# A change to a kernel

A Trainium2 kernel in raw Bass. Each change is traced through the code before it is run; then its result is given, and at the end why.

## The inputs

From the reference program:

~~~python
D_MODEL = 1024
BATCH = 1
SEQ = 512
DEPTH = 2
N_HEADS = 16
N_KV_HEADS = 2
HEAD_DIM = 64
GROUP = N_HEADS // N_KV_HEADS
ROT_DIM = HEAD_DIM // 4
ROPE_THETA = 500000.0
WINDOW = 128
BLOCK = 128
CONV_CH = D_MODEL // 2
CONV_WIDTH = 31
D_FF = -(-(8 * D_MODEL) // (3 * 256)) * 256
EPS = 1e-6
Q_W = N_HEADS * HEAD_DIM
KV_W = N_KV_HEADS * HEAD_DIM
IN_W = Q_W + 2 * KV_W + 2 * CONV_CH + 2 * D_MODEL
SPLITS = tuple(int(s) for s in np.cumsum([Q_W, KV_W, KV_W, CONV_CH, CONV_CH, D_MODEL])[:])
DEPTH_2 = 1
EXPAND = 2
D_MIX = EXPAND * D_MODEL
D_SSD = D_MIX // 2
D_SB = D_MIX - D_SSD
N_SSD_HEADS = D_SSD // HEAD_DIM
N_SB_HEADS = D_SB // HEAD_DIM
SSD_GROUPS = 2
SSD_STATE = 128
CONV_WIDTH_2 = 4
D_CONV = D_SSD + 2 * SSD_GROUPS * SSD_STATE
SSD_CHUNK = 128
SB_BLOCK = 128
D_FF_2 = -(-8 * D_MODEL // (3 * 256)) * 256
N_MOD = 6
IN_SPLITS = [int(s) for s in np.cumsum([D_SSD, D_CONV, N_SSD_HEADS, D_SB, D_SB])]
D_IN_PROJ = IN_SPLITS[-1] + D_SB
def setup_inputs(seed=0):
    out = dict(first_inputs(seed))
    for name, value in second_inputs(seed + 1).items():
        if name != "x":
            out[name + "_2"] = value
    return out
def setup_inputs(seed=0):
    import zlib
    import numpy as np
    out = dict(_drawn_inputs(seed))
    spreads = {}
    factors = {'norm_mix': 4.391,
     'q_norm': 8.0,
     'k_norm': 8.0,
     'sinks': 8.0,
     'conv_b': 2.93,
     'conv_ln_g': 5.027,
     'conv_ln_b': 5.571,
     'norm_ffn': 2.827,
     'b_ada_2': 5.878,
     'norm1_w_2': 8.0,
     'conv_b_2': 64.0,
     'd_skip_2': 200.0,
     'ssd_norm_w_2': 173.07,
     'q_norm_w_2': 80.627,
     'k_norm_w_2': 86.918,
     'norm2_w_2': 22.727}
    for name, (base, spread) in spreads.items():
        noise = np.random.default_rng([zlib.crc32(name.encode()), seed]).standard_normal(out[name].shape)
        drawn = base * np.exp(spread * noise) if base else spread * noise
        out[name] = __import__('jax').numpy.asarray(drawn.astype(out[name].dtype))
    for name, factor in factors.items():
        out[name] = (out[name] * factor).astype(out[name].dtype)
    return out
~~~

## The kernel

This version passes the check below. Parts that the changes do not touch are left out, as marked.

~~~python
import concourse.bass as bass
from concourse import mybir
from contextlib import ExitStack
F32, F32R, BF16, I32 = mybir.dt.float32, mybir.dt.float32r, mybir.dt.bfloat16, mybir.dt.int32
ACT, ALU = mybir.ActivationFunctionType, mybir.AluOpType
AX = mybir.AxisListType
P, T, D = 128, 512, 1024
KT = D // P
BLK = T // P
DEPTH = 2
HD, NH = 64, 16
FT = 22
# ... lines 13 to 22 left out
    at, out = 0, {}
# ... lines 24 to 27 left out
LAYER_PARAMS, LAYER_COLS = columns([("norm_mix", KT), ("norm_ffn", KT), ("qk_gain", 9), ("sink", NH),
# ... lines 29 to 34 left out
CONSTS, N_CONSTS = columns([("ident", P), ("ones", P), ("halves", 64), ("later", P), ("keep", P), ("swap", P),
                            ("cos", T), ("sin", T)])
def build(nc, x_t, stream, ada, params, consts, masks, out_t):
    ctx = ExitStack()
    with ctx:
        def sb(name, shape, dt=F32, on=ctx):
            return on.enter_context(nc.sbuf_tensor(name, shape, dt))
        def stage(name):
            return ctx.enter_context(nc.semaphore(name))
# ... lines 44 to 56 left out
        win_mask, diag_mask = sb("win_mask", [P, 2 * 2 * P], BF16), sb("diag_mask", [P, P], BF16)
        ident_bf = sb("ident_bf", [P, P], BF16)
# ... lines 59 to 64 left out
        neg_sink = sb("neg_sink", [P, NH])
        row_max, neg_max, sink_arg = sb("row_max", [P, 2, 4]), sb("neg_max", [P, 2, 4]), sb("sink_arg", [P, 2, 4])
        touched = row_max[:, 1, 0:1]
        den, sink_exp, rden = sb("den", [P, 2, 4]), sb("sink_exp", [P, 2, 4]), sb("rden", [P, 2, 4])
# ... lines 69 to 76 stand in the diff
            conv = sb("conv", [P, CT, T], F32, region)
            q_floor, k_root, k_rstd = (sb(n, [P, w], F32, region) for n, w in (("q_floor", BLK), ("k_root", 2 * BLK), ("k_rstd", 2 * BLK)))
            q_root, q_scale, q_minus = (sb(n, [P, BLK * NH], F32, region) for n in ("q_root", "q_scale", "q_minus"))
# ... lines 80 to 88 left out
        with ExitStack() as region:
# ... lines 90 to 94 left out
            with ExitStack() as before_heads:
# ... lines 96 to 99 left out
                to_end, whole = sb("to_end", [P, BLK, NH], F32, before_heads), sb("whole", [P, BLK, NH], F32, before_heads)
            sb("under_v2", [P, BLK, D], F32, region)
            acs_t = sb("acs_t", [P, T], F32, region)
            dt_acs = sb("dt_acs", [P, 2, BLK, NH], F32, region)
# ... lines 104 to 117 left out
        bank = ctx.enter_context(nc.psum_tensor("bank", [P, 8, T], F32))
# ... lines 119 to 123 left out
        part_at = [slice(SB_FIRST, SB_ALL), slice(0, SB_FIRST)]
# ... lines 125 to 142 left out
        lin_free = stage("lin_free")
        k_wide, k_spread, rows_scaled, turned_rows = (stage(n) for n in ("k_wide", "k_spread", "rows_scaled", "turned_rows"))
# ... lines 145 to 151 stand in the diff
        merged, mh_ready, ml_ready = stage("merged"), stage("mh_ready"), stage("ml_ready")
        ffn_silu, ffn_act, ah_ready, al_ready = (stage(n) for n in ("ffn_silu", "ffn_act", "ah_ready", "al_ready"))
# ... lines 154 to 174 left out
        square_sums = stage("square_sums")
        sum_ready = stage("sum_ready")
# ... lines 177 to 183 stand in the diff
        ssd_added = stage("ssd_added")
        def par_l(l, name, j=0, n=1):
# ... lines 186 to 193 left out
        ident, ones, swap, halves = cst_of("ident"), cst_of("ones"), cst_of("swap"), cst_of("halves")
        cos, sin = cst_of("cos"), cst_of("sin")
        minus_later, keep = cst_of("later"), cst_of("keep")
        minus_ones, head_blocks = keep, swap
        SQ_MIX, SQ_QK, SQ_LN, SQ_FFN, SQ_LAYER = 0, 8, 17, 21, 29
        M_U, M_K, M_KSPREAD, M_V, M_VT, M_GU, M_LAYER = 0, 8, 12, 18, 19, 21, 65
# ... lines 200 to 204 left out
        EARLY_GATES, AHEAD = 2, 2
# ... lines 206 to 220 left out
        PAIRS = NH // 2
# ... lines 222 to 230 left out
        pick = block_sum[:, 0:NH]
# ... lines 232 to 240 left out
        END_AT = 2 * BLK * NH
        acc_of = lambda i: bank[:, 4 + i % 3, :]
        half_cols = [slice(0, T // 2), slice(T // 2, T)]
# ... lines 244 to 249 left out
        RSTD_AT = END_AT + BLK * NH
# ... lines 251 to 254 left out
        def rotary(t, first, n):
            at = slice(R_AT + first, R_AT + first + n)
# ... lines 257 to 262 stand in the diff
            sp.dma_start(raw[:, 0, :], stream[0]).then_inc(raw_in[0], 16)
            sp.dma_start(par[:, 0:KT], params[:, 0:KT]).then_inc(norm_in, 16)
# ... lines 265 to 268 left out
            first = CONSTS["keep"][0]
# ... lines 270 to 320 left out
        def _(pool):
            def rest(c, slot, raw_slot):
                pool.wait_ge(hi_ready, c + 1)
                nc.gpsimd.tensor_tensor(wl[:, slot, :], raw[:, raw_slot, :], wh[:, slot, :].bitcast(F32),
                                        ALU.subtract).then_inc(lo_ready, 1)
# ... lines 326 to 364 left out
            def ssd_rest(t):
                pool.wait_ge(ssdh_ready, t + 1)
                nc.gpsimd.tensor_tensor(sl_[:, t, :], z[:, t, :], sh_[:, t, :].bitcast(F32), ALU.subtract).then_inc(ssdl_ready, 1)
# ... lines 368 to 373 left out
            def square_rest(i):
                item = SB + S_HEADS + i
                pool.wait_ge(sq_ready, item + 1)
                nc.gpsimd.tensor_tensor(square_lo[:, i % 2, :], tmp[:, item % 2, :], square_hi[:, i % 2, :].bitcast(F32), ALU.subtract).then_inc(square_split, 1)
# ... lines 378 to 395 left out
            def soft_rest(t, p, e):
                pool.wait_ge(soft_ready, piece(t, p, e) + 1)
                nc.gpsimd.tensor_tensor(soft_lo[:, e, part_at[p]], soft[e][:, part_at[p]], soft_hi[:, e, part_at[p]].bitcast(F32), ALU.subtract).then_inc(soft_split, 1)
# ... lines 399 to 427 left out
        def _(act):
            links = [0]
            def link(instruction):
                links[0] += 1
                instruction.then_inc(act_linked, 1)
                act.wait_ge(act_linked, links[0])
# ... lines 434 to 439 left out
            def round_slot(c, slot, raw_slot, landed, wait_used=True):
# ... lines 441 to 443 left out
                af(wh[:, slot, :], raw[:, raw_slot, :], ACT.Copy).then_inc(hi_ready, 1)
# ... lines 445 to 456 left out
            def first_gained(t):
                act.wait_ge(x_in[t // 2], 16)
                af(hh[:, t, :], x[:, t, :], ACT.Copy, scale=par_l(0, "norm_mix", t)).then_inc(hh_ready, 1)
# ... lines 460 to 478 left out
            for l in range(DEPTH):
                c0, m0, s0 = l * C_LAYER, l * M_LAYER, l * SQ_LAYER
                if l:
                    for t in range(KT):
                        act.wait_ge(x_new, 16 * l - 8 + t + 1)
                        af(hh[:, t, :], x[:, t, :], ACT.Copy, scale=par_l(l, "norm_mix", t)).then_inc(hh_ready, 1)
# ... lines 485 to 487 left out
                    link(af(touched[:, :], eps[:, :], ACT.Sqrt))
                    root_of_sum(2 * l + 1)
                multiplied = [0]
                def products(i):
                    n = PRODUCTS_AT.get(i, 0)
                    for j in range(multiplied[0], multiplied[0] + n):
# ... lines 494 to 497 left out
                        else:
                            if j > 4:
                                act.wait_ge(tap_added, N_ADDS * l + j - 4)
                            af(th[:, 0, 4 + (j - 1) % 4, :], glu[:, 1, j:j + T], ACT.Copy, scale=w).then_inc(tap_ready, 1)
# ... lines 502 to 515 left out
                for t in range(KT):
# ... lines 517 to 520 left out
                    af(q[:, t, :], bank[:, M_Q[t] % 4, :], ACT.Copy, scale=par_l(l, "qk_gain", 1 + t)).then_inc(lin_free, 1)
                    if t == 0:
                        root_of(s0 + SQ_QK + 1, k_root[:, :], bank[:, 4, KSUM:KSUM + 2 * BLK], 1.0 / HD)
# ... lines 524 to 526 left out
                for n in range(BLK):
                    last = af(q_root[:, n * NH:n * NH + NH], bank[:, 4, QSUM + n * NH:QSUM + n * NH + NH], ACT.Sqrt, bias=q_floor[:, n:n + 1])
# ... lines 529 to 538 left out
                    round_chunk(c0 + C_GATE + g + RW)
                for g in range(EARLY_GATES):
                    gate(g)
# ... lines 542 to 581 stand in the diff
                    af(q[:, 2 * j:2 * j + 2, n * P:n * P + P],
# ... lines 583 to 599 stand in the diff
                        for t in range(CT):
                            act.wait_ge(centred, CT * l + (t + 1 if t < 3 else CT))
# ... lines 602 to 605 left out
                    if g == LN_HI:
                        for t in range(CT):
                            act.wait_ge(silu_ready, CT * l + t + 1)
                            af(ch[:, t, :], conv[:, t, :], ACT.Copy, scale=0.5).then_inc(ch_ready, 1)
                    if g:
# ... lines 611 to 616 stand in the diff
                after_out(0)
                probs_out(14)
# ... lines 619 to 631 left out
                for t in range(KT):
# ... lines 633 to 636 left out
                    af(hh[:, t, :], x[:, t, :], ACT.Copy, scale=par_l(l, "norm_ffn", t)).then_inc(hh_ready, 1)
# ... lines 638 to 641 left out
                with act.Fori(0, FT // 2) as i:
                    for p in range(2):
# ... lines 644 to 648 left out
                        af(ah[:, bass.ts(i * 2 + p, T)], tmp[:, 4 + p, :], ACT.Copy).then_inc(ah_ready, 1)
# ... lines 650 to 664 left out
            def norm1_gain(t):
                af(norm1_gained[:, t, :], x[:, t, :], ACT.Copy, scale=mod_gain[:, 0, t:t + 1]).then_inc(gained, 1)
# ... lines 667 to 669 left out
            link(af(touched[:, :], eps[:, :], ACT.Sqrt))
            act.wait_ge(mod_ready, 2)
            for t in range(6):
                act.wait_ge(x_new, XN - 8 + t + 1)
                norm1_square(t, slice(0, T)).then_inc(sq_ready, 1)
# ... lines 675 to 680 left out
            for u in range(2 * KT):
                h, t = u // KT, u % KT
                act.wait_ge(xn_ready, u + 1)
                af(hh[:, t, half_cols[h]], norm1_shift[u % 4], ACT.Copy).then_inc(hh_ready, 1)
# ... lines 685 to 694 left out
            af(neg_a[:, :], par_m("a_log"), ACT.Exp).then_inc(neg_a_ready, 1)
# ... lines 696 to 698 left out
            for i in range(XT + 1):
# ... lines 700 to 706 left out
                if i == 11:
                    act.wait_ge(end_diff, 1)
                    af(whole[:, :, :].rearrange("p a b -> p (a b)"), bank[:, 7, END_AT:END_AT + BLK * NH], ACT.Exp)
                    af(to_end[:, :, :], to_end[:, :, :], ACT.Exp).then_inc(end_exp, 1)
# ... lines 711 to 714 left out
            def exp_within(t):
                for e in range(2):
                    act.wait_ge(run_diff, 2 * t + e + 1)
                    af(within[t % 2][e], within[t % 2][e], ACT.Exp).then_inc(diff_exp, 1)
            def exp_across(t):
                act.wait_ge(run_diff, 2 * t + 2)
                for e in range(2):
                    af(bank[:, e, :], bank[:, e, :], ACT.Exp).then_inc(run_exp, 1)
# ... lines 723 to 730 left out
            for t in range(KT):
# ... lines 732 to 738 left out
                if t == 0:
                    for g in range(2):
                        act.wait_ge(bn_turned, g + 1)
                        af(bn[:, g, :, :].rearrange("p a b -> p (a b)"), bank[:, 4 + g, :], ACT.Copy).then_inc(bn_out, 1)
            def copy_v(t):
# ... lines 744 to 746 left out
                af(v_tmp[t % 2][:, :], bank[:, 6, :], ACT.Copy).then_inc(v2_copied, 1)
# ... lines 748 to 773 left out
            for t in range(KT):
# ... lines 775 to 779 left out
                af(sh_[:, t, :], z[:, t, :], ACT.Copy).then_inc(ssdh_ready, 1)
            def head_root_of(j):
                act.wait_ge(sq_used, SB + S_HEADS + j + 1)
                af(bank[:, HEAD_BANK[j], :], bank[:, HEAD_BANK[j], :], ACT.Sqrt, bias=eps[:, :], scale=1.0 / HD).then_inc(head_root, 1)
# ... lines 784 to 791 left out
            def heads_out(t):
                act.wait_ge(o_ready, t + 1)
                af(oh[:, t, :], bank[:, 7, :], ACT.Copy).then_inc(oh_ready, 1)
            act.preload_act_table_set("natural_log_exp_and_others")
            def log_of(t, p):
                for heads in [(0,), (1,)] if p else [(0, 1)]:
                    for e in heads:
                        act.wait_ge(abs_ready, piece(t, p, e) + 1)
                        af(log1p[e][:, part_at[p]], log1p[e][:, part_at[p]], ACT.Exp, scale=-1.0).then_inc(log_exp, 1)
# ... lines 801 to 803 left out
            def weights(t, p):
                for e in range(2):
                    act.wait_ge(cum_ready, piece(t, p, e) + 1)
                    af(weight[:, e, part_at[p]], logit[e][p], ACT.Exp).then_inc(weight_ready, 1)
# ... lines 808 to 826 left out
            def gain_of(t):
                af(x_gained[:, t, :], x[:, t, :], ACT.Copy, scale=mod_gain[:, 1, t:t + 1]).then_inc(gained, 1)
# ... lines 829 to 842 left out
            for u in range(2 * KT):
                h, t = u // KT, u % KT
                act.wait_ge(xn_ready, 2 * KT + u + 1)
                af(hh[:, t, half_cols[h]], tmp[:, 2 + u % 4, half_cols[h]], ACT.Copy).then_inc(hh_ready, 1)
# ... lines 847 to 856 left out
            with act.Fori(0, FT // 2) as i:
                for p in range(2):
# ... lines 859 to 864 left out
                    af(ah[:, bass.ts(i * 2 + p, T)], tmp[:, 4 + p, :], ACT.Copy).then_inc(ah_ready, 1)
# ... lines 866 to 868 left out
        def _(dve):
# ... lines 870 to 872 left out
            def link(instruction):
                links[0] += 1
                instruction.then_inc(dve_linked, 1)
                dve.wait_ge(dve_linked, links[0])
# ... lines 877 to 895 left out
            nc.vector.memset(win_mask[:, :], 0.0).then_inc(zeros_ready, 1)
            def first_rest(c):
                dve.wait_ge(hi_ready, c + 1)
                tt(wl[:, c, :], raw[:, c, :], wh[:, c, :].bitcast(F32), ALU.subtract).then_inc(lo_ready, 1)
            for l in range(DEPTH):
                c0, m0 = l * C_LAYER, l * M_LAYER
                def gained_rest(nu, t, gain):
                    dve.wait_ge(hh_ready, 8 * nu + t + 1)
                    stt(hl[:, t, :], x[:, t, :], gain, hh[:, t, :].bitcast(F32), ALU.mult, ALU.subtract).then_inc(hl_ready, 1)
# ... lines 905 to 930 left out
                if l == 0:
# ... lines 932 to 936 left out
                    nc.vector.tensor_copy(win_mask[:, :], tmp[:, 4, :])
                    nc.vector.tensor_copy(diag_mask[:, :], tmp[:, 5, 0:P])
                    nc.vector.tensor_copy(ident_bf[:, :], ident).then_inc(consts_ready, 1)
                    dve.wait_ge(consts_ready, 1)
                link(ts(neg_sink[:, :], par_l(l, "sink", 0, NH), -1.0, None, ALU.mult))
                ts(par_l(l, "conv_w", 0, CT * TAPS), par_l(l, "conv_w", 0, CT * TAPS), 0.5, None, ALU.mult)
                link(nc.vector.memset(glu[:, :, 0:TAPS - 1], 0.0))
                dve.wait_ge(sum_ready, 2 * l + 1)
                ts(q_floor[:, :], bank[:, 5, 0:BLK], HD * EPS / D, HD * EPS * EPS, ALU.mult, ALU.add)
# ... lines 946 to 948 left out
                def taps(n):
                    for t, j in own[tapped[0]:tapped[0] + n]:
                        w, acc = par_l(l, "conv_w", t * TAPS + j), bank[:, max(5, 4 + t), :]
                        if j == 0:
                            link(ts(acc, glu[:, t, j:j + T], w, None, ALU.mult))
                        else:
                            link(stt(acc, glu[:, t, j:j + T], w, acc, ALU.mult, ALU.add))
# ... lines 956 to 978 left out
                for t in range(KT):
                    if t == 1:
                        invert(k_rstd[:, :], k_root[:, :])
                        nc.vector.tensor_copy(tmp[:, 2, :].rearrange("p (a b) -> p a b", b=HD), k_rstd[:, :].unsqueeze(2).to_broadcast([P, 2 * BLK, HD])).then_inc(k_wide, 1)
# ... lines 983 to 989 left out
                tt(v_t[:, :], bank[:, M_V % 4, :], rstd[:, :], ALU.mult).then_inc(lin_free, 1)
                taps(4)
                def gate(g, b):
                    dve.wait_ge(used, c0 + C_GATE + g + 1)
                    if g >= 2:
                        dve.wait_ge(gate_tanh, 16 * l + g - 1)
# ... lines 996 to 1026 stand in the diff
                def scaled_silu(t):
                    dve.wait_ge(conv_tanh, CT * l + t + 1)
                    stt(conv[:, t, :], tmp[:, LN_TMP[t], :], 1.0, conv[:, t, :], ALU.add, ALU.mult).then_inc(silu_ready, 1)
                def out_rest(t):
                    dve.wait_ge(ch_ready, CT * l + t + 1)
                    stt(cl[:, t, :], conv[:, t, :], 0.5, ch[:, t, :].bitcast(F32), ALU.mult, ALU.subtract).then_inc(cl_ready, 1)
# ... lines 1033 to 1046 left out
                def merged_rest(m):
                    dve.wait_ge(mh_ready, KT * l + m + 1)
                    stt(ml[:, m, :], tmp[:, 4 + m % 2, :], 0.5, mh[:, m, :].bitcast(F32), ALU.mult, ALU.subtract).then_inc(ml_ready, 1)
                maxima(0)
                maxima(1)
                gate(2, 6)
                normalise(0)
# ... lines 1054 to 1059 stand in the diff
                    if g == LN_VAR:
                        dve.wait_ge(ln_summed, l + 1)
# ... lines 1062 to 1065 left out
                    elif g < CO_FROM:
                        maxima(g + AHEAD)
                    if g == LN_SUM:
# ... lines 1069 to 1071 left out
                        link(tt(tmp[:, 5, :], conv[:, 2, :], conv[:, 3, :], ALU.add))
# ... lines 1073 to 1077 left out
                    if g == LN_SQUARES:
                        dve.wait_ge(sq_ready, l * SQ_LAYER + SQ_LN + CT)
                        tt(tmp[:, 0, :], tmp[:, 0, :], tmp[:, 1, :], ALU.add)
                        link(tt(tmp[:, 4, :], tmp[:, 4, :], tmp[:, 5, :], ALU.add))
                        tt(tmp[:, 0, :], tmp[:, 0, :], tmp[:, 4, :], ALU.add).then_inc(sq_used, CT)
                    if g < CO_FROM:
# ... lines 1084 to 1088 left out
                        if g == LN_REST:
                            maxima(g + AHEAD)
                        if g in (4, 8, 12):
                            dve.wait_ge(pv_out, 16 * l + g)
# ... lines 1093 to 1096 left out
                        normalise(g + AHEAD)
# ... lines 1098 to 1102 left out
                                dve.wait_ge(conv_normed, CT * l + t + 1)
                                ts(conv[:, t, :], conv[:, t, :], par_l(l, "ln_g", t), par_l(l, "ln_b", t), ALU.mult, ALU.add).then_inc(conv_scaled, 1)
# ... lines 1105 to 1116 stand in the diff
                gate_conv(3, 1)
                merge(3)
# ... lines 1119 to 1124 stand in the diff
                merged_rest(KT - 4)
                merged_rest(KT - 3)
                gate_conv(KT - 2, 2)
                gate_conv(KT - 1, 3)
                dve.wait_ge(pv_out, 16 * l + 16)
# ... lines 1130 to 1145 left out
                with dve.Fori(0, FT // 2) as i:
                    for p in range(2):
# ... lines 1148 to 1158 left out
                        tt(al[:, bass.ts(i * 2 + p, T)], tmp[:, 4 + p, :], ah[:, bass.ts(i * 2 + p, T)].bitcast(F32), ALU.subtract).then_inc(al_ready, 1)
                dve.wait_ge(cond_ready, 1)
                for a in range(24):
# ... lines 1162 to 1169 left out
                    if kk == KT - 1:
                        link(nc.vector.transpose(tmp_flat[:, 2 * T:4 * T], ada_acc[:, j, :]))
                        link(nc.vector.reduce_sum(mod_part[:, 32 * j:32 * j + 32], tmp_flat[:, 2 * T:4 * T].rearrange("p (a b) -> p a b", b=32), AX.X))
                for quarter in range(1, 4):
                    link(tt(mod_part[0:32, :], mod_part[0:32, :], mod_part[32 * quarter:32 * quarter + 32, :], ALU.add))
# ... lines 1175 to 1177 left out
                for quarter in range(4):
                    at = slice(32 * quarter, 32 * quarter + 32)
# ... lines 1180 to 1229 left out
            def norm1_rest(u):
                h, t = u // KT, u % KT
                dve.wait_ge(hh_ready, 8 * N1 + u + 1)
                tt(hl[:, t, half_cols[h]], norm1_shift[u % 4], hh[:, t, half_cols[h]].bitcast(F32), ALU.subtract).then_inc(hl_ready, 1)
# ... lines 1234 to 1246 left out
            for i in range(XT):
# ... lines 1248 to 1259 left out
                if i == 2:
# ... lines 1261 to 1270 left out
                    tt(running_split[HD:P, :], acs_t[HD:P, :], running_split[HD:P, :].bitcast(F32), ALU.subtract).then_inc(dt_ready, 1)
                if i == 5:
                    dve.wait_ge(dt_turned, 1)
                    nc.vector.tensor_copy(dt_acs[:, :, :, :].rearrange("p a b c -> p (a b c)"), bank[:, 7, 0:2 * BLK * NH]).then_inc(dt_acs_ready, 1)
                if i == 8:
                    dve.wait_ge(end_ready, 1)
                    nc.vector.tensor_copy(rstd_col, bank[:, 7, RSTD_AT:RSTD_AT + BLK])
                    tt(to_end[:, :, :].rearrange("p a b -> p (a b)"), bank[:, 7, END_AT:END_AT + BLK * NH], acs_n.rearrange("p a b -> p (a b)"), ALU.subtract).then_inc(end_diff, 1)
# ... lines 1279 to 1282 left out
            for g in range(2):
                dve.wait_ge(cb_ready, g + 1)
                tt(cb[:, g, :].rearrange("p (a b) -> p a b", a=BLK), bank[:, 6, :].rearrange("p (a b) -> p a b", a=BLK) if g == 0 else bank[:, 7, :].rearrange("p (a b) -> p a b", a=BLK),
                                 keep.unsqueeze(1).to_broadcast([P, BLK, P]), ALU.mult).then_inc(cb_out, 1)
            for u in range(8):
# ... lines 1288 to 1291 left out
                tt(xg[:, b, hf * T:hf * T + T].rearrange("p (a b) -> p a b", b=HD),
                                   bank[:, 4 + u % 4, :].rearrange("p (a b) -> p a b", b=HD),
                                   dt_n[:, b, 8 * hf:8 * hf + 8].unsqueeze(2).to_broadcast([P, 8, HD]), ALU.mult).then_inc(xg_ready, 1)
# ... lines 1295 to 1389 left out
            def absolute(t, p, e):
                dve.wait_ge(logit_ready, piece(t, p, e) + 1)
                ts(log1p[e][:, part_at[p]].bitcast(I32), logit[e][p].bitcast(I32), 0x7FFFFFFF, None, ALU.bitwise_and).then_inc(abs_ready, 1)
# ... lines 1393 to 1407 left out
            def heads_out(t):
                dve.wait_ge(oh_ready, t + 1)
                tt(ol[:, t, :], bank[:, 7, :], oh[:, t, :].bitcast(F32), ALU.subtract).then_inc(ol_ready, 1)
# ... lines 1411 to 1453 left out
            def shifted_rest(u):
                h, t = u // KT, u % KT
                dve.wait_ge(hh_ready, 8 * N2 + 8 + u + 1)
                tt(hl[:, t, half_cols[h]], tmp[:, 2 + u % 4, half_cols[h]], hh[:, t, half_cols[h]].bitcast(F32), ALU.subtract).then_inc(hl_ready, 1)
# ... lines 1458 to 1475 left out
            with dve.Fori(0, FT // 2) as i:
                for p in range(2):
# ... lines 1478 to 1486 left out
                    tt(al[:, bass.ts(i * 2 + p, T)], tmp[:, 4 + p, :], ah[:, bass.ts(i * 2 + p, T)].bitcast(F32), ALU.subtract).then_inc(al_ready, 1)
# ... lines 1488 to 1494 left out
        def _(pe):
# ... lines 1496 to 1546 left out
            for l in range(DEPTH):
# ... lines 1548 to 1570 left out
                else:
                    def zeros(n):
                        for _ in range(n):
                            last = mm(bank[:, 7, :], win_mask[:, 0:P], win_mask[:, :], start=True, stop=True)
# ... lines 1575 to 1620 left out
                for t in range(1, KT):
# ... lines 1622 to 1625 left out
                    if t == 2:
                        pe.wait_ge(k_wide, l + 1)
                        pe.wait_ge(lin_free, m0 + M_KSPREAD - 3)
                        for n in range(BLK):
                            last = mm(bank[:, M_KSPREAD % 4, n * P:n * P + P], tmp[:, 2, n * P:n * P + P], ident, start=True, stop=True)
# ... lines 1631 to 1637 left out
                for b in range(BLK):
                    last = nc.tensor.transpose(bank[:, M_VT % 4, b * P:b * P + P], v_t[:, b * P:b * P + P], ident)
                last.then_inc(vt_turned, 1)
                tile(c0 + C_GATE + 1, (c0 + C_GATE + 1) % RW, M_V % 4, hh, hl)
                def scores(g):
                    n, j = group(g)
                    lo, b = (P if n == 0 else 0), 2 * (g % 2)
# ... lines 1645 to 1647 left out
                    if g == 0:
                        pe.wait_ge(consts_ready, 1)
                        pe.wait_ge(lin_free, m0 + M_VT + 1)
                        pe.wait_ge(gate_free, 16 * l + 1)
# ... lines 1652 to 1667 stand in the diff
                    pe.wait_ge(lo_ready, c + 1)
                    if m == 0:
                        pe.wait_ge(gate_free, 16 * l + 16)
                    elif m == 1:
                        pe.wait_ge(exp_ready, 16 * l + 15)
# ... lines 1673 to 1685 left out
                for g in range(16):
                    n, j = group(g)
# ... lines 1688 to 1695 left out
                    if g > CO_FROM:
                        out(2 * (g - CO_FROM), 6)
# ... lines 1698 to 1710 stand in the diff
                    if g + AHEAD < 16:
                        scores(g + AHEAD)
# ... lines 1713 to 1722 left out
                    if g == 15:
                        pe.wait_ge(exp_ready, 16 * l + 16)
                        out(KT - 2, 2)
                        out(KT - 1, 3)
# ... lines 1727 to 1737 stand in the diff
                pe.wait_ge(co_out, KT * l + KT - 2)
                two_tiles(c0 + C_WO, mh, ml, with_merged)
# ... lines 1740 to 1778 left out
            def last_two(m, first, width):
                ends = []
                for kk in (FT - 2, FT - 1):
                    at = slice(kk * T + first, kk * T + first + width)
                    slot, w, dst = (cd + kk) % RW, slice(m * P, m * P + P), bank[:, m, first:first + width]
                    mm(dst, wh[:, slot, w], ah[:, at], start=False, stop=first > 0, skip_group_check=first > 0)
                    mm(dst, wh[:, slot, w], al[:, at], start=False, stop=first > 0, skip_group_check=first > 0)
                    ends.append(mm(dst, wl[:, slot, w], ah[:, at], start=False, stop=first > 0 or kk == FT - 1, skip_group_check=first > 0))
# ... lines 1787 to 1807 left out
            def lin(c, m, before=lambda kk: None):
                pe.wait_ge(lin_free, m - 3)
                tile(c, c % RW, m % 4, hh, hl, before)
# ... lines 1811 to 1948 left out
            def between(i):
                def put(kk):
                    if i == 0 and kk == 6:
                        turn_v(KT - 1)
                        sum_y(1)
                    if kk in SQUARES_IN[i]:
                        head_squares(SQUARES_IN[i][kk])
                return put
            for i in range(16):
                if i == 0:
                    pe.wait_ge(across_ready, NH)
# ... lines 1960 to 2113 left out
def arrange(inputs):
    import numpy as np
    f = {name: np.asarray(a) for name, a in inputs.items()}
    heads = np.arange(NH * HD).reshape(NH, HD)
    pairs = np.stack([heads[:NH // 2], heads[NH // 2:]], axis=1).reshape(-1)
# ... lines 2119 to 2121 left out
    turned = np.concatenate([np.arange(16, HD), np.arange(16), HD + np.arange(HD)])
    turned_pairs = pairs.reshape(-1, 2 * HD)[:, turned].reshape(-1)
    def weave(a, b):
        return np.stack([a, b], axis=1).reshape(-1, P, D)
# ... lines 2126 to 2128 left out
    for l in range(DEPTH):
        w = f["w_in"][l]
        at = np.cumsum([0, NH * HD, P, P, CT * P, CT * P, D, D])
# ... lines 2132 to 2134 left out
        chunks += [weave(tiles(wug), tiles(wu)), tiles(wk[:, turned]), tiles(wq[:, turned_pairs]), tiles(wv), tiles(wga[:, pairs]), tiles(wgb[:, pairs]),
                   co, tiles(f["w_out"][l][pairs]), weave(tiles(gu[:, :FT * P]), tiles(gu[:, FT * P:])),
                   f["w_down"][l].reshape(FT, P, D)]
        two = lambda g: np.concatenate([g, g])[:, None]
        cols += [col(f["norm_mix"][l]), col(f["norm_ffn"][l]), two(f["k_norm"][l])[turned], np.repeat(two(f["q_norm"][l])[turned], 8, axis=1),
                 np.broadcast_to(f["sinks"][l][None], (P, NH)),
# ... lines 2141 to 2143 left out
    at = np.cumsum([0, D, XT * P, NH, D, D, D])
    wz, wxbc, wdt, wq, wk, wv = (w[:, a:b] for a, b in zip(at[:-1], at[1:]))
    wdt = np.concatenate([wdt, np.zeros((D, HD - NH), w.dtype)] * 2, axis=1)
# ... lines 2147 to 2149 left out
    few = lambda v: np.concatenate([v, np.zeros(HD - NH, v.dtype)] * 2)[:, None]
    cols += [col(f["c_2"][0]), col(f["b_ada_2"][0]), col(f["norm1_w_2"][0]), col(f["norm2_w_2"][0]),
             f["conv_w_2"][0].reshape(4, XT, P).transpose(2, 1, 0).reshape(P, XT * 4), col(f["conv_b_2"][0]),
             few(f["dt_bias_2"][0]), few(f["a_log_2"][0]), col(np.repeat(f["d_skip_2"][0], HD)), col(f["ssd_norm_w_2"][0]),
             two(f["q_norm_w_2"][0]), two(f["k_norm_w_2"][0])]
    stream = np.concatenate(chunks)
    par = np.concatenate(cols, axis=1)
    i = np.arange(P)
    cst = np.zeros((P, N_CONSTS), np.float32)
    def put(name, value):
        a, n = CONSTS[name]
        cst[:, a:a + n] = value
    put("ident", np.eye(P))
    put("ones", 1.0)
    sw = np.zeros((P, P))
# ... lines 2165 to 2167 left out
    put("swap", sw)
    hv = np.zeros((P, 64))
# ... lines 2170 to 2176 stand in the diff
    cs, sn = np.ones((P, T), np.float32), np.zeros((P, T), np.float32)
    for at in range(0, P, 16):
        cs[at:at + 8], cs[at + 8:at + 16] = np.cos(ang), np.cos(ang)
        sn[at:at + 8], sn[at + 8:at + 16] = -np.sin(ang), np.sin(ang)
    put("cos", cs)
    put("sin", sn)
    s = np.arange(2 * P)[None, :]
    rel = i[:, None] + P - s
    win = np.where((rel >= 0) & (rel < P), 0.0, NEG).astype(np.float32)
    masks = np.concatenate([win, win, np.where(i[:, None] >= i[None, :], NEG, 0.0)], axis=1).astype(np.float32)
# ... lines 2187 to 2189 left out
def kernel(**inputs):
    import numpy as np
# ... lines 2192 to 2195 left out
    for name, a in arrange(inputs).items():
        a = np.ascontiguousarray(a)
# ... lines 2198 to 2202 left out
    out = np.asarray(r.results[0]["out_t"])
    return out.transpose(2, 1, 0).reshape(1, T, D)
~~~

## The check

Each version is built for the chip and then run in the instruction-level simulator with its race detector on. The run must end, and the outputs must be finite and agree with the reference within bounds. A version can fail by a data race, a semaphore race, a deadlock, NaN or inf, wrong values, a read of memory that it has not written, or a refusal by the build. The simulator fills memory that was never written with NaN and refuses most reads of bytes that still belong to an earlier tile.

## Change 1, to the kernel above

~~~diff
--- before.py
+++ after.py
@@ -69,8 +69,8 @@
         with ExitStack() as region:
             q = sb("q", [P, KT, T], F32, region)
             th = sb("th", [P, 2, KT, T], F32, region)
-            prob = sb("prob", [P, 2, 4, 2 * P], F32, region)
-            prob_t = sb("prob_t", [P, 2, 4, P], F32, region)
+            prob = sb("prob", [P, 2, 4, P], F32, region)
+            prob_t = sb("prob_t", [P, 2, 2, 4, P], F32, region)
             k = sb("k", [P, T], F32, region)
             v_t, v = sb("v_t", [P, T], F32, region), sb("v", [P, BLK, P], F32, region)
             glu = sb("glu", [P, CT, T + TAPS - 1], F32, region)
@@ -145,7 +145,8 @@
         rows_in, rows_back = [stage(f"rows_in{b}") for b in range(3)], [stage(f"rows_back{b}") for b in range(3)]
         half_tanh, glu_ready, vt_turned = (stage(n) for n in ("half_tanh", "glu_ready", "vt_turned"))
         scores_ready, max_ready, exp_ready, probs_ready = (stage(n) for n in ("scores_ready", "max_ready", "exp_ready", "probs_ready"))
-        turned, turned_out, pv_ready, pv_out = (stage(n) for n in ("turned", "turned_out", "pv_ready", "pv_out"))
+        turned, turned_out, kept_out, pv_ready, pv_out = (stage(n) for n in ("turned", "turned_out", "kept_out", "pv_ready", "pv_out"))
+        base_ready = stage("base_ready")
         gate_free, gate_tanh = stage("gate_free"), stage("gate_tanh")
         conv_ready, mean_ready, centred, conv_normed, conv_scaled, conv_tanh = (stage(n) for n in ("conv_ready", "mean_ready", "centred", "conv_normed", "conv_scaled", "conv_tanh"))
         silu_ready, ch_ready, cl_ready = stage("silu_ready"), stage("ch_ready"), stage("cl_ready")
@@ -177,7 +178,6 @@
         down_ready = stage("down_ready")
         soft_split, sums_ready = stage("soft_split"), stage("sums_ready")
         third_ready, third_joined, second_joined = stage("third_ready"), stage("third_joined"), stage("second_joined")
-        masked = stage("masked")
         v2_copied = stage("v2_copied")
         half_ready, x_half = stage("half_ready"), stage("x_half")
         down_half, x_down_half, z_ready = stage("down_half"), stage("x_down_half"), stage("z_ready")
@@ -257,6 +257,13 @@
             return k[at, :] if t == KT else q[at, t, :]
         def group(g):
             return g % 4, g // 4
+        def kept_before(l, g):
+            return 12 * l + g - (g + 3) // 4
+        def score_block(g, w):
+            b = 2 * (g % 2)
+            return bank[:, b:b + 2, :].rearrange("p a (c w d) -> p (a c) w d", c=2, w=2)[:, :, w, :]
+        turned_bank = lambda g: 5 - g % 2
+        v_step = v_t[:, :].rearrange("p (a b) -> p a b", a=BLK)
         block = ctx.enter_context(nc.Block())
         @block.sync
         def _(sp):
@@ -542,40 +549,35 @@
                     products(C_GATE + g)
                 def exps(g):
                     n, j = group(g)
-                    lo = P if n == 0 else 0
-                    b = 2 * (g % 2)
                     act.wait_ge(max_ready, 2 * (16 * l + g) + 1)
-                    if g >= 2:
-                        act.wait_ge(turned, 16 * l + g - 1)
                     for i in range(4):
-                        kv, at = i // 2, n * NH + 2 * (2 * j + i % 2) + i // 2
-                        af(prob[:, g % 2, i, lo:], bank[:, b + kv, (i % 2) * 2 * P + lo:(i % 2 + 1) * 2 * P], ACT.Exp,
+                        at = n * NH + 2 * (2 * j + i % 2) + i // 2
+                        af(prob[:, g % 2, i, :], prob[:, g % 2, i, :], ACT.Exp,
                            bias=neg_max[:, g % 2, i:i + 1], scale=q_scale[:, at:at + 1], accum_out=den[:, g % 2, i:i + 1])
                     act.wait_ge(max_ready, 2 * (16 * l + g) + 2)
                     af(sink_exp[:, g % 2, :], sink_arg[:, g % 2, :], ACT.Exp).then_inc(exp_ready, 1)
-                def put_mask(g):
-                    lo = P if group(g)[0] == 0 else 0
-                    b = 2 * (g % 2)
-                    act.wait_ge(exp_ready, 16 * l + g - 1)
-                    af(bank[:, b:b + 2, :].rearrange("p a (c d) -> p (a c) d", c=2)[:, :, lo:],
-                       win_mask[:, lo:2 * P].unsqueeze(1).to_broadcast([P, 4, 2 * P - lo]), ACT.Copy).then_inc(masked, 1)
+                def base(g):
+                    act.wait_ge(scores_ready, 16 * l + g + 1)
+                    if g >= 2:
+                        act.wait_ge(turned, 16 * l + g - 1)
+                    before = score_block(g, 0) if group(g)[0] else win_mask[:, P:2 * P].unsqueeze(1).to_broadcast([P, 4, P])
+                    af(prob[:, g % 2, :, :], before, ACT.Copy).then_inc(base_ready, 1)
                 def merged_hi(m):
                     act.wait_ge(merged, KT * l + m + 1)
                     af(mh[:, m, :], tmp[:, 4 + m % 2, :], ACT.Copy, scale=0.5).then_inc(mh_ready, 1)
                 def after_out(i):
                     act.wait_ge(used, c0 + C_CO + i + 1)
                     round_chunk(c0 + C_CO + i + RW)
+                base(0)
+                base(1)
                 exps(0)
                 exps(1)
-                put_mask(2)
                 gate(2)
                 def probs_out(g):
                     act.wait_ge(turned, 16 * l + g + 1)
-                    if g >= 1:
-                        act.wait_ge(pv_ready, 16 * l + g)
-                    if group(g)[0] > 0:
-                        af(prob_t[:, 0, :, :], bank[:, 4, :].rearrange("p (a b) -> p a b", a=4), ACT.Copy)
-                    af(prob_t[:, 1, :, :], bank[:, 5, :].rearrange("p (a b) -> p a b", a=4), ACT.Copy).then_inc(turned_out, 1)
+                    if g >= 2:
+                        act.wait_ge(pv_ready, 16 * l + g - 1)
+                    af(prob_t[:, g % 2, 0, :, :], bank[:, turned_bank(g), :].rearrange("p (a b) -> p a b", a=4), ACT.Copy).then_inc(turned_out, 1)
                 def attention_out(g):
                     n, j = group(g)
                     act.wait_ge(pv_ready, 16 * l + g + 1)
@@ -583,17 +585,16 @@
                        bank[:, 7, 0:2 * P].rearrange("p (a b) -> p a b", a=2), ACT.Copy).then_inc(pv_out, 1)
                 for g in range(CO_FROM):
                     probs_out(g)
+                    if g + AHEAD < 16:
+                        base(g + AHEAD)
                     if g in (LN_TANH, LN_TANH + 1):
                         for t in (0, 1) if g == LN_TANH else (2, 3):
                             act.wait_ge(conv_scaled, CT * l + t + 1)
                             af(tmp[:, LN_TMP[t], :], conv[:, t, :], ACT.Tanh, scale=0.5).then_inc(conv_tanh, 1)
                     if g == 0:
-                        put_mask(3)
                         gate(3)
                     if g + AHEAD < 16:
                         exps(g + AHEAD)
-                    if g + 2 * AHEAD < 16:
-                        put_mask(g + 2 * AHEAD)
                     if g == 0:
                         products(C_GATE + 2)
                     if g == LN_MEAN:
@@ -611,6 +612,7 @@
                         gate(g + 3)
                     attention_out(g)
                 probs_out(13)
+                base(15)
                 exps(15)
                 attention_out(13)
                 merged_hi(0)
@@ -996,31 +998,41 @@
                     tt(tmp[:, 2 + g % 2, :], bank[:, b, :], rstd[:, :], ALU.mult).then_inc(gate_free, 1)
                 gate(0, M_Q[6] % 4)
                 dve.wait_ge(vt_turned, l + 1)
-                nc.vector.tensor_copy(v[:, :, :], bank[:, M_VT % 4, :].rearrange("p (a b) -> p a b", a=BLK)).then_inc(lin_free, 2)
+                v_bank = bank[:, M_VT % 4, :].rearrange("p (a b) -> p a b", a=BLK)
+                link(nc.vector.tensor_copy(v[:, :, :], v_bank))
+                tt(v_step[:, 1:BLK, :], v_bank[:, 1:BLK, :], v[:, 0:BLK - 1, :], ALU.subtract).then_inc(lin_free, 2)
                 invert(q_scale[:, :], q_root[:, :])
                 ts(q_minus[:, :], q_scale[:, :], -1.0, None, ALU.mult)
                 taps(len(own) - tapped[0])
                 gate(1, M_V % 4)
                 def maxima(g):
                     n, j = group(g)
-                    lo, b, s = (P if n == 0 else 0), 2 * (g % 2), g % 2
+                    s = g % 2
                     pairs_of = lambda ap: ap.rearrange("p (c t) -> p c t", c=2)
                     of_heads = lambda ap: pairs_of(ap)[:, :, 2 * j:2 * j + 2]
                     dve.wait_ge(scores_ready, 16 * l + g + 1)
-                    link(nc.vector.reduce_max(row_max[:, s, :], bank[:, b:b + 2, :].rearrange("p a (c d) -> p (a c) d", c=2)[:, :, lo:], AX.X))
+                    dve.wait_ge(base_ready, 16 * l + g + 1)
+                    link(nc.vector.copy_predicated(prob[:, s, :, :], minus_later.bitcast(I32).unsqueeze(1).to_broadcast([P, 4, P]), score_block(g, 1)))
+                    link(nc.vector.reduce_max(row_max[:, s, :], prob[:, s, :, :], AX.X))
                     minus = q_minus[:, n * NH + 4 * j:n * NH + 4 * j + 4].rearrange("p (t c) -> p c t", c=2)
                     link(tt(pairs_of(row_max[:, s, :]), pairs_of(row_max[:, s, :]), minus, ALU.mult))
                     tt(pairs_of(neg_max[:, s, :]), pairs_of(row_max[:, s, :]), of_heads(neg_sink[:, :]), ALU.min).then_inc(max_ready, 1)
                     dve.wait_ge(max_ready, 2 * (16 * l + g) + 1)
                     tt(pairs_of(sink_arg[:, s, :]), of_heads(par_l(l, "sink", 0, NH)), pairs_of(neg_max[:, s, :]), ALU.add).then_inc(max_ready, 1)
                 def normalise(g):
-                    (n, j), s = group(g), g % 2
-                    lo = P if n == 0 else 0
+                    s = g % 2
                     dve.wait_ge(exp_ready, 16 * l + g + 1)
                     link(tt(den[:, s, :], den[:, s, :], sink_exp[:, s, :], ALU.add))
                     link(nc.vector.reciprocal(rden[:, s, :], den[:, s, :]))
-                    w = 2 * P - lo
-                    tt(prob[:, s, :, lo:], prob[:, s, :, lo:], rden[:, s, :].unsqueeze(2).to_broadcast([P, 4, w]), ALU.mult).then_inc(probs_ready, 1)
+                    tt(prob[:, s, :, :], prob[:, s, :, :], rden[:, s, :].unsqueeze(2).to_broadcast([P, 4, P]), ALU.mult).then_inc(probs_ready, 1)
+                def keep_own(g):
+                    if group(g)[0] == 0:
+                        return
+                    dve.wait_ge(turned_out, 16 * l + g + 1)
+                    if g >= 2:
+                        dve.wait_ge(pv_ready, 16 * l + g - 1)
+                    tt(prob_t[:, g % 2, 1, :, :], bank[:, turned_bank(g), :].rearrange("p (a b) -> p a b", a=4),
+                       keep.unsqueeze(1).to_broadcast([P, 4, P]), ALU.mult).then_inc(kept_out, 1)
                 def gate_attention(m):
                     dve.wait_ge(gate_tanh, 16 * l + m + 1)
                     stt(q[:, m, :], th[:, 1, m, :], 1.0, q[:, m, :], ALU.add, ALU.mult).then_inc(gated, 1)
@@ -1054,6 +1066,7 @@
                 normalise(1)
                 gate(3, 4)
                 for g in range(CO_FROM):
+                    keep_own(g)
                     if g == LN_MEAN:
                         dve.wait_ge(mean_ready, l + 1)
                         ts(tmp[:, 5, :], bank[:, 6, :], -1.0 / (CT * P), None, ALU.mult).then_inc(mean_out, 1)
@@ -1105,12 +1118,14 @@
                         if g == LN_TANH:
                             scaled_silu(0)
                             scaled_silu(1)
+                keep_own(13)
                 maxima(15)
                 merge(0)
                 gate_conv(1, 1)
                 normalise(15)
                 merge(1)
                 gate_conv(2, 6)
+                keep_own(14)
                 merged_rest(0)
                 merge(2)
                 merged_rest(1)
@@ -1119,6 +1134,7 @@
                 merged_rest(2)
                 merged_rest(3)
                 gate_conv(4, 6)
+                keep_own(15)
                 merge(4)
                 gate_conv(5, 1)
                 merge(5)
@@ -1652,16 +1668,13 @@
                     if g == 1:
                         pe.wait_ge(gate_free, 16 * l + EARLY_GATES)
                     if g >= 2:
-                        pe.wait_ge(masked, 14 * l + g - 1)
-                    else:
-                        for kv in range(2):
-                            mm(bank[:, b + kv, :], ident_bf[:, :], win_mask[:, :], start=True, stop=False, skip_group_check=True)
+                        pe.wait_ge(max_ready, 2 * (16 * l + g - 1))
                     for i in range(2):
                         c = i * 2 * P
                         for kv in range(2):
                             half = slice(HD * kv, HD * kv + HD)
                             last = mm(bank[:, b + kv, c + lo:c + 2 * P], q[half, 2 * j + i, n * P:n * P + P],
-                                      k[half, (n - 1) * P + lo:n * P + P], start=False, stop=True, skip_group_check=True)
+                                      k[half, (n - 1) * P + lo:n * P + P], start=i == 0, stop=True, skip_group_check=True)
                     last.then_inc(scores_ready, 1)
                 def out(m, b):
                     c = c0 + C_CO + m // 2
@@ -1698,13 +1711,13 @@
                     pe.wait_ge(probs_ready, 16 * l + g + 1)
                     if g == 0:
                         pe.wait_ge(conv_ready, (CT - 1) * (l + 1))
-                    else:
-                        pe.wait_ge(turned_out, 16 * l + g)
                     if g == 1:
                         pe.wait_ge(gate_free, 16 * l + 4)
-                    for w in range(1 if n == 0 else 0, 2):
-                        for i in range(4):
-                            last = nc.tensor.transpose(bank[:, 4 + w, i * P:i * P + P], prob[:, g % 2, i, w * P:w * P + P], ident)
+                    if g >= 2:
+                        pe.wait_ge(turned_out, 16 * l + g - 1)
+                        pe.wait_ge(kept_out, kept_before(l, g - 1))
+                    for i in range(4):
+                        last = nc.tensor.transpose(bank[:, turned_bank(g), i * P:i * P + P], prob[:, g % 2, i, :], ident)
                     last.then_inc(turned, 1)
                     if g == CO_FROM:
                         out(0, 6)
@@ -1727,11 +1740,16 @@
                     pe.wait_ge(turned_out, 16 * l + g + 1)
                     if g >= 1:
                         pe.wait_ge(pv_out, 16 * l + g)
-                    for w in range(1 if n == 0 else 0, 2):
+                    for kv in range(2):
+                        half = slice(HD * kv, HD * kv + HD)
+                        last = mm(bank[half, 7, 0:2 * P], v[:, max(n - 1, 0), half], prob_t[:, g % 2, 0, 2 * kv:2 * kv + 2, :].rearrange("p a b -> p (a b)"),
+                                  start=True, stop=n == 0)
+                    if n:
+                        pe.wait_ge(kept_out, kept_before(l, g + 1))
                         for kv in range(2):
                             half = slice(HD * kv, HD * kv + HD)
-                            last = mm(bank[half, 7, 0:2 * P], v[:, n - 1 + w, half], prob_t[:, w, 2 * kv:2 * kv + 2, :].rearrange("p a b -> p (a b)"),
-                                      start=w == (1 if n == 0 else 0), stop=w == 1)
+                            last = mm(bank[half, 7, 0:2 * P], v_step[:, n, half], prob_t[:, g % 2, 1, 2 * kv:2 * kv + 2, :].rearrange("p a b -> p (a b)"),
+                                      start=False, stop=True)
                     last.then_inc(pv_ready, 1)
                 def with_merged(kk):
                     pe.wait_ge(ml_ready, KT * l + kk + 1)
@@ -2170,7 +2188,7 @@
     hv[:64, 30] = 1.0
     hv[64:, 31] = 1.0
     put("halves", hv)
-    put("later", -1.0 * (i[:, None] >= i[None, :]))
+    put("later", np.where(i[:, None] >= i[None, :], -1.0, 0.0))
     put("keep", i[:, None] <= i[None, :])
     inv = np.float32(500000.0) ** (-np.arange(0, 16, 2, dtype=np.float32) / np.float32(16))
     ang = np.arange(T, dtype=np.float32)[None, :] * inv.astype(np.float32)[:, None]
~~~

### Trace

1. The hunks in order.
   - `prob` becomes [P,2,4,P] and `prob_t` becomes [P,2,2,4,P].
   - Semaphores `kept_out` and `base_ready` are added; `masked` is removed.
   - Helpers `kept_before`, `score_block`, `turned_bank` (banks 5 and 4) and `v_step` (a view of `v_t`) are added.
   - ACT: `exps` works in place on `prob`, `put_mask` becomes `base`, and `probs_out` takes one bank.
   - ACT: `base(g + AHEAD)` is placed in the loop, and `base(15)` after it.
   - DVE: `v_step` is made, `maxima` gains a predicated copy, and `normalise` is narrowed.
   - DVE: `keep_own` is added, called in the loop and for 13, 14 and 15.
   - PE: the mask matmuls go, `start=i == 0`, four transposes per group, and PV as a base plus a step.
   - Host: `later` has +0.0 in place of -0.0.

2. Space. `prob` was 2·4·256·4 = 8192 bytes and is now 4096. `prob_t` was 4096 and is now 8192. The net change is zero, and one semaphore is added.

3. Does the merged score cover the window? `rel = i + P - s` must lie in [0,128). The previous block therefore allows key s > i and the own block allows key ≤ i. These partition 128 columns, so one key per column survives. `copy_predicated` overwrites where `later` is nonzero, i ≥ j, with `score_block(g, 1)`. The old expression `-1.0 * False` is -0.0, whose integer bits are nonzero; `np.where(..., -1.0, 0.0)` gives zero bits, so the mask is right.

4. For n = 0, `before` is `win_mask[:, P:2 * P]`: 0 for j ≤ i, NEG elsewhere. The predicated copy replaces the zeros, and NEG remains where j > i. The half with w = 0, which `scores` does not write when `lo = P`, is never read. `win_mask` is written by DVE before `consts_ready`. PE waits for that in `scores(0)`, and ACT waits `scores_ready`, so the read is ordered.

5. Shapes and operands. `"p a (c w d) -> p (a c) w d"` has a stepping 512 and c stepping 256 with count 2, so they merge. Row index is 2·kv + i, as in `exps`. The predicated copy has one PSUM tensor input, an SBUF mask and an SBUF output, all from partition 0. The Trainium skill allows one PSUM tensor input for VectorE, and the quadrants agree. The mask is 4 bytes wide, as is the data.

6. PSUM bits in `scores`. For bank b, i = 0 has `start=True`, which clears the whole bank, and i = 1 writes columns 256 onward with `start=False`. By the Trainium skill's PSUM page, clear bits mean overwrite. Each kv has its own bank, and nothing else writes it between. No old score is added.

7. Score bank reuse. `scores(2)` waits `max_ready` ≥ 2·(16l+1), which is both increments of `maxima(0)`. `maxima(0)` itself waited `base_ready`, so the ACT and DVE reads are both over. `scores(15)` waits 2·(16l+14), the end of `maxima(13)`. The two readers never share a bank at once, because `maxima(g)` waits for `base(g)`.

8. `prob` slots. `base(2)` waits `turned` ≥ 16l+1, the transposes of group 0. `base(15)` waits 16l+14, group 13. At l = 1, `base(0)` follows layer 0's `probs_out` waits. DVE's copy follows `base_ready`, `exps` follows `max_ready`, and `normalise` follows `exp_ready`. `den` and `neg_max` of a slot are rewritten only after `normalise(g-2)`, which precedes `maxima(g)` on DVE.

9. Turned banks. Group 0 uses bank 5, group 1 bank 4. Bank 5 was guarded by `conv_ready` at g = 0. `gate(3, 4)` reads bank 4, and PE at g = 1 still waits `gate_free` 16l+4. At g = 2, bank 5 needs group 0's readers gone: `turned_out` ≥ 16l+1 and `kept_before(l, 1)` = 12l+0. At g = 3: `turned_out` ≥ 16l+2 and `kept_before(l, 2)` = 12l+1, which is group 1. At g = 15, `kept_before(l, 14)` = 14−4 = 10 covers groups through 13. The totals agree: 12 per layer.

10. Is there an ACT/DVE collision on a turned bank? `keep_own(g)` waits `turned_out` ≥ 16l+g+1, so ACT's copy has finished. PE meanwhile transposes into the other bank. Closed.

11. `prob_t` slots. `probs_out(g)` and `keep_own(g)` wait `pv_ready` ≥ 16l+g−1, meaning PV of g−2. At l = 1 the first two groups follow ACT's `attention_out` and DVE's `pv_out` 16 wait from layer 0.

12. Arithmetic of PV. Every key takes `v[n-1]`; `keep` (key partition ≤ query column on the transposed tile) adds `v[n] - v[n-1]`. The sum equals the windowed product. For n = 0, `v[:, 0]` is used with future weights zero. The PV halves lie on partitions 0-63 and 64-127, so the second `start=True` does not clear the first group's bits.

13. `v_step` overwrites `v_t`. DVE waits `vt_turned`, placed on the last transpose, before writing. The copy into `v` is linked before the subtraction reads it, and `lin_free` +2 moved to the subtraction, so bank 3 is released later. PE's wait for `M_VT + 1` = 20 passes only after that +2, covering `v` and `v_step`. Layer 1 rewrites `v_t` after `pv_out` 16. Closed on printed lines.

14. Are `keep` and `later` in place? `minus_ones, head_blocks = keep, swap` reuses the storage of `keep`, which raises the question of an early overwrite. `cb` still multiplies by `keep` in the second model, so it holds its constant through both layers. The constant loads and their waits are left out; DVE already reads `ident` before `consts_ready`, though whether `later` and `keep` share that wait is not printed.

15. Deadlock, middle trip g = 5. PE transposes 5 (needs `normalise(5)` from DVE trip 3 and `keep_own(3)`), then `scores(7)` needs `maxima(5)` from trip 3. ACT does `probs_out(5)`, `base(7)`. DVE does `keep_own(5)`, then `maxima(7)`. PE runs PV 5, then ACT `attention_out(5)`. No cycle appears.

16. The tail. `keep_own(13)` needs `probs_out(13)`, which precedes `base(15)`. `maxima(15)` follows. `normalise(15)` needs `exps(15)`, ahead of `attention_out(13)` on ACT. `keep_own(14)` follows `gate_conv(2, 6)`; `out(2, 6)` is issued at PE g = 14 ahead of the transposes, and PV 14 comes later. ACT reaches `probs_out(14)` after `merged_hi(0)`, which needs `merge(0)`, already issued.

17. `keep_own(15)` follows `merged_rest(3)` and `gate_conv(4, 6)`. `out(4, 6)` precedes transposes 15, so that is consistent. A cycle would need ACT to put `attention_out(15)` before `merged_hi(3)`; those ACT lines are left out, so this is an open risk and not a finding.

18. Weighing. No printed line gives a failure. The remaining risks are the unseen ACT tail order, the constant loads, and unseen uses of banks 4 and 5. The riskiest new access is DVE's `keep_own` read of the turned bank against PE's next transposes, closed by `pe.wait_ge(kept_out, kept_before(l, g - 1))`. The forecast is a pass.

Verdict before the run: it passes the check (chance of passing: 77 in 100).

### Result

The version passed the check. It also gave the right result on a Trainium2 chip.

## Why change 1 passed

A near version failed with a data race:

~~~text
PsumBankConflict: PSUM bank conflict (core 0): DVE READ(bank) and the earlier Activation READ(bank) both use PSUM bank 4, partitions 0-31, and nothing orders them: the earlier instruction is Activation instruction #130 and engine DVE is only synchronized with Activation instructions through #128.
Prior Instruction I-1392 : ACT Activation wait:S[turned]>=2 out=[dt.float32@prob_t_set+1024:[[2048, 128], [1, 512]]] in=[dt.float32@bank_set+2048:[[4096, 128], [1, 512]], 0, 1, 0] func=ActivationFunctionType.Copy  update:S[turned_out]++1
[cut]
~~~

From that version to this one:

~~~diff
--- before.py
+++ after.py
@@ -1029,5 +1029,5 @@
                     if group(g)[0] == 0:
                         return
-                    dve.wait_ge(turned, 16 * l + g + 1)
+                    dve.wait_ge(turned_out, 16 * l + g + 1)
                     if g >= 2:
                         dve.wait_ge(pv_ready, 16 * l + g - 1)
~~~

`probs_out(g)` on ACT and `keep_own(g)` on DVE both read `bank[:, turned_bank(g), :]` once group g is transposed, so they are the two readers most easily brought together. The line that separates them is `dve.wait_ge(turned_out, 16 * l + g + 1)`: ACT's copy carries `.then_inc(turned_out, 1)`, so DVE starts only when that copy has completed.

In the near version the line waited on `turned`. PE's transposes raise that semaphore, and ACT waits on it as well, so both readers were released together. The message shows this for group 1. I-1392 waits `S[turned]>=2`, reads `bank_set+2048` (bank 4, which is `turned_bank(1)`) and writes `prob_t_set+1024` (slot 1). DVE's knowledge of ACT ended at #128, while this copy is #130.

The rule is in the message and the PSUM page of the Trainium skill. Two engines may not use one bank and quadrant at once, reads against reads included, and the page measured ScalarE-read with VectorE-read as an error. The next writer is held as well: transposes into the same bank two groups later wait `turned_out` at `16 * l + g - 1` and `kept_out` at `kept_before(l, g - 1)`.

The trace in hindsight. The forecast was right. Step 10 decided it: it asked about this pair and closed it with the `turned_out` wait that the near version lacked. Step 18 instead ranked the read against "PE's next transposes" as riskiest.

Step 17 is false in "A cycle would need ACT to put `attention_out(15)` before `merged_hi(3)`". That is not the only way: `merged_hi(4)` ahead of `probs_out(15)` would also close one, since `merge(4)` follows `keep_own(15)` on DVE. The recounted waits and sizes hold, among them `kept_before(l, 14)` = 12l+10.

Steps 14 and 17 left doubts on lines left out, about the constant loads and the ACT tail. The pass settles both for the simulator, and the right result on the chip agrees.

To carry over. When a change gives a PSUM bank a second reader on another engine, check that this reader waits on the first reader's completion and not only on the producer that releases both. Two reads of one bank and quadrant also conflict.
